# A change to a kernel

A Trainium2 kernel in Tile. Each change is traced through the code before it is run; then its result is given, and at the end why.

## The inputs

From the reference program:

~~~python
D_MODEL = 1024
BATCH = 1
SEQ = 256
DEPTH = 2
DEC_BATCH = 8
DEC_SEQ = 4
PAST_LEN = 1024
PAGE_SIZE = 128
N_BRANCH = 4
BRANCH_W = D_MODEL // 4
NORM_EPS = 1e-6
A_BLOCKS = 4
A_BLOCK_W = BRANCH_W // A_BLOCKS
A_CONV_W = 4
A_C = 8.0
B_HEAD = 64
B_HEADS = BRANCH_W // B_HEAD
B_DECAY_LORA = 64
B_AAA_LORA = 64
B_GATE_LORA = 128
B_GN_EPS = 64e-5
B_SPLITS = (BRANCH_W, BRANCH_W, BRANCH_W, B_DECAY_LORA, B_AAA_LORA, B_GATE_LORA)
B_COLS = BRANCH_W * 3 + B_DECAY_LORA + B_AAA_LORA + B_GATE_LORA
C_HEADS = 4
C_EXPAND = 128
C_VDIM = BRANCH_W // C_HEADS
C_FDIM = C_HEADS * C_EXPAND
C_CHUNK = 64
D_HEADS = 4
D_HEAD = BRANCH_W // D_HEADS
D_PATTERNS = ((128, 1), (512, 4), (2048, 16))
D_WIN_MAX = 2048
D_QBLOCK = 128
ROPE_THETA = 10000.0
NEG_INF = -1e30
D_FF = 3 * D_MODEL
FFN_CONV_W = 3
N_IN = 2 * BRANCH_W + B_COLS + 2 * C_FDIM + 5 * BRANCH_W + N_BRANCH * D_MODEL
kernel_name = 'hybrid_rglru_rwkv7_hgrn2_dilated_step'
~~~

The reference program's inputs, by name, type and shape:

~~~text
x_prompt: float32 [1, 256, 1024]
x_sample: float32 [8, 4, 1024]
state_a_h: float32 [2, 8, 256]
state_a_conv: float32 [2, 8, 3, 256]
state_b_wkv: float32 [2, 8, 4, 64, 64]
state_b_shift: float32 [2, 8, 1024]
state_c_s: float32 [2, 8, 4, 128, 64]
cache_d_k: float32 [2, 8, 1024, 4, 64]
cache_d_v: float32 [2, 8, 1024, 4, 64]
state_ffn_conv: float32 [2, 8, 2, 3072]
norm1_g: float32 [2, 1024]
w_in: float32 [2, 1024, 7936]
a_conv_w: float32 [2, 4, 256]
a_conv_b: float32 [2, 256]
a_gx_w: float32 [2, 4, 64, 64]
a_gx_b: float32 [2, 256]
a_ga_w: float32 [2, 4, 64, 64]
a_ga_b: float32 [2, 256]
a_lambda: float32 [2, 256]
b_mu: float32 [2, 1024]
b_w0: float32 [2, 256]
b_w2: float32 [2, 64, 256]
b_a0: float32 [2, 256]
b_a2: float32 [2, 64, 256]
b_g2: float32 [2, 128, 256]
b_k_k: float32 [2, 256]
b_k_a: float32 [2, 256]
b_r_k: float32 [2, 4, 64]
b_ln_w: float32 [2, 256]
b_ln_b: float32 [2, 256]
c_lb: float32 [2, 512]
c_norm_g: float32 [2, 64]
w_branch: float32 [2, 4, 256, 1024]
w_out: float32 [2, 1024, 1024]
norm2_g: float32 [2, 1024]
ffn_w_gate: float32 [2, 1024, 3072]
ffn_w_up: float32 [2, 1024, 3072]
ffn_conv_w: float32 [2, 3, 3072]
ffn_conv_b: float32 [2, 3072]
ffn_w_down: float32 [2, 3072, 1024]
final_norm_g: float32 [1024]
~~~

## The kernel

This version passes the check below. Parts that the changes do not touch are left out, as marked.

~~~python
from contextlib import ExitStack
import numpy as np
import concourse.bass as bass
import concourse.tile as tile
from concourse import mybir
from concourse._compat import with_exitstack
F32 = mybir.dt.float32
F32R = mybir.dt.float32r
U8 = mybir.dt.uint8
AF = mybir.ActivationFunctionType
ALU = mybir.AluOpType
AX = mybir.AxisListType
PSUM = bass.MemoryType.PSUM
ADD, SUB, MUL, MAX = ALU.add, ALU.subtract, ALU.mult, ALU.max
P = 128
DM = 1024
KT = DM // P
TP = 256
NB = 8
TS = 4
NS = NB * TS
N = TP + NS
L = 2
# ... lines 24 to 54 left out
def _constants():
    c = np.zeros((P, NCST), np.float32)
    more = {}
# ... lines 58 to 77 left out
    rb, rt = i // 16, i % 4
    pos = np.concatenate([dkeys(), 1024 + np.arange(NS) % TS])
    own = np.concatenate([np.full(640, -1), np.arange(NS) // TS])
# ... lines 81 to 105 left out
    same = s // TS == t // TS
# ... lines 107 to 110 left out
    putm("sdg", s == t)
    return {"cst": c, "msk": m, **{k: v.astype(np.float32) for k, v in more.items()}}
def dkeys():
# ... lines 114 to 124 stand in the diff
        "D": (4, 5, 6, 7, 8, 9)}
ORDER = "pA pB pC g0 g2 pD g1 g3"
@with_exitstack
def trunk(ctx, tc, I, O):
    nc = tc.nc
    V, G, S = nc.vector, nc.gpsimd, nc.scalar
# ... lines 131 to 137 left out
    def R(shape, tag, dt=F32):
        size, bufs = TAGS[tag]
        assert int(np.prod(shape[1:])) * 4 <= size, (shape, tag)
        return sb.tile(shape, dt, name=nm(tag), tag=tag, bufs=bufs)
    def T(tag, w=N, dt=F32):
        return R([P, w], tag, dt)
    def X(tag):
# ... lines 145 to 152 stand in the diff
        S.activation(o, i, f, **kw)
    def lnexp():
        load = tc.keep_in_program_order(S.preload_act_table_set("natural_log_exp_and_others"))
        return tc.issue_after(load.ins)
    def tt(e, o, a, b, op):
        e.tensor_tensor(o, a, b, op)
# ... lines 159 to 165 left out
    def bc(ap, axis, shape):
        return ap.unsqueeze(axis).to_broadcast(shape)
# ... lines 168 to 174 left out
    for dst, src, k in ((x, I["xT"], 0), (early, I["w1"][0, 2], 0), (x, I["xT"], 2), (x, I["xT"], 4),
                        (early, I["w1"][0, 2], 4), (x, I["xT"], 6)):
# ... lines 177 to 194 left out
    def C(name, a=0, b=None):
        w = dict(CONSTS)[name]
        return cst[:, COFF[name] + a:COFF[name] + (w if b is None else b)]
    def M(name):
        return msk[:, MOFF[name]:MOFF[name] + dict(MASKS)[name]]
    def Mn(name, n):
        return bc(M(name), 1, [P, n, dict(MASKS)[name]])
    ident = C("ident")
    blk = cp.tile([P, 2, P], F32R, name="blk")
    bones, cent = blk[:, 0], blk[:, 1]
# ... lines 205 to 260 left out
    def chunk(src, raw=None):
# ... lines 262 to 281 left out
    def split(tags, src, scale=None, eng=None):
# ... lines 283 to 290 left out
    def exact(o, m, src, tag, eng=None):
        h, lo = split(tag, src, eng=eng)
        mm(o, m, h, stop=False)
        mm(o, m, lo, start=False)
# ... lines 295 to 317 left out
    def first_norm():
# ... lines 319 to 329 left out
        def squares(k):
# ... lines 331 to 333 left out
            late = pin(V.tensor_tensor(q, q, q2, ADD))
# ... lines 335 to 351 left out
        pin(S.activation(r, p, AF.Ln, scale=1.0 / DM, bias=eps))
# ... lines 353 to 356 left out
    def need(cols, j):
        while j not in cols:
            yield "wait"
        return cols.pop(j)
    def rows(h):
        return slice(64 * (h % 2), 64 * (h % 2) + 64)
    def hr(h):
        return slice(NS * h, NS * h + NS)
    def branch_a(l, cols, rs, ys):
        st = R([P, 2, NB, 4], "sm")
# ... lines 367 to 391 left out
        for i in range(2):
            e = ex[i]
            xc = T("a", w)
# ... lines 395 to 404 stand in the diff
            a, tn = e[:, 0:w], T("a", w)
            act(tn, ga, AF.Tanh, scale=dcol(l, "sp", i), bias=dcol(l, "sp", i))
            act(a, ga, AF.Exp, scale=dcol(l, "sn", i), bias=dcol(l, "sn", i))
            stt(gx, gx, 1.0, xc, ADD, MUL)
# ... lines 409 to 412 left out
        for xc, gx, ga, a, tn in st2:
            act(ga, ga, AF.Ln)
        for xc, gx, ga, a, tn in st2:
            act(ga, ga, AF.Exp, scale=-0.5)
        for i, (xc, gx, ga, a, tn) in enumerate(st2):
# ... lines 418 to 434 left out
        ys[0] = y
    def branch_b(l, cols, rs, ys_, spawn):
        sh = R([P, 8, NB], "sm")
        G.dma_start(sh, I["bsh"][l])
        lora = R([P, 2, 256], "kb")
# ... lines 440 to 442 left out
        for j in (6, 7, 2, 0, 4, 3, 1, 5):
# ... lines 444 to 456 left out
            elif j == 7:
                act(t, t, AF.Tanh, scale=0.5)
# ... lines 459 to 479 stand in the diff
            lc = T("b")
            V.tensor_tensor_scan(lc, C("rst"), lw, 0.0, MUL, ADD)
# ... lines 482 to 490 stand in the diff
        for q in pre:
            act(q[3], q[3], AF.Exp, scale=-0.5, bias=ln2x10)
        for i in range(2):
            lw, ta, lc, kk = pre[i]
            k2 = T("b")
# ... lines 496 to 504 stand in the diff
                if c < 2:
# ... lines 506 to 520 left out
            at.append(lw)
            rt.append(ep)
            bt.append(b)
# ... lines 524 to 545 stand in the diff
            V.copy_predicated(Y, M("sdg"), ones[:, :NS])
            V.copy_predicated(Y, M("s1"), abT)
            V.transpose(Xi, Y)
            for n, mk in enumerate(("sus", "sui", "sui")):
                V.copy_predicated(zs[:, n], M(mk), p[:, (n + 1) * NS:(n + 2) * NS])
# ... lines 551 to 626 stand in the diff
                    for h in range(2):
# ... lines 628 to 635 stand in the diff
                act(ab[r:r + 32, o], p[r:r + 32, :, r:r + 64], AF.Copy)
                act(ab[r + 32:r + 64, o, 0:32], p[r + 32:r + 64, :, r + 32:r + 64], AF.Copy)
            act(abo[0:64, o], p[0:64, :, 64:128], AF.Copy)
        Y4, X4 = (T("b", 256).rearrange("p (a b) -> p a b", a=8) for _ in range(2))
        G.tensor_copy(Y4, bc(C("id4"), 1, [P, 8, 32]))
# ... lines 641 to 682 stand in the diff
        for k in range(4):
            o = slice(32 * k, 32 * k + 32)
# ... lines 685 to 718 stand in the diff
                    mm(p[:, i * P:(i + 1) * P], at[i][:, s], st[:, i], start=i == 0, stop=False)
            for i in range(2):
# ... lines 721 to 745 stand in the diff
                for i in range(2):
                    for h in range(2):
                        act(nst[rows(h), i, hc(h)], p[rows(h), i * 64:i * 64 + 64], AF.Copy,
                            scale=fac[rows(h), 2 * i:2 * i + 1])
            else:
                nst = R([P, 2, 64], "sm")
                for h in range(2):
                    tt(V, nst[rows(h)], p[rows(h), :P].rearrange("p (i v) -> p i v", i=2), st[rows(h), :, hc(h)], ADD)
# ... lines 754 to 787 stand in the diff
        for i in range(2):
# ... lines 789 to 797 stand in the diff
    def branch_c(l, i, cols, rs, ys):
        W2, PW = 2 * N, 2 * TP
        def pr(t, h):
            return t[:, h * TP:(h + 1) * TP]
        def sa(t, h):
            return t[:, PW + h * NS:PW + (h + 1) * NS]
# ... lines 804 to 821 left out
        while len(ys["c1"]) < 2:
            yield "wait"
# ... lines 824 to 835 left out
        for h in range(2):
            V.tensor_tensor_scan(pr(b, h), C("crst", 0, 256), pr(f, h), 0.0, MUL, ADD)
        V.tensor_tensor_scan(b[:, PW:], C("crst", 256, 320), f[:, PW:], 0.0, MUL, ADD)
        yield
# ... lines 840 to 862 stand in the diff
            def bl(t):
                return t[:, :w].rearrange("p (x m) -> p x m", m=2 * m)
            d = f if m in (1, 4, 16) else T("c2", W2)
            tt(G, bl(d), bl(b), bl(b)[:, :, m - 1:m].to_broadcast([P, nb, 2 * m]), SUB)
            lo, hi = bl(d)[:, :, :m], bl(d)[:, :, m:]
            act(lo, lo, AF.Exp, scale=-1.0)
# ... lines 869 to 875 stand in the diff
        for w in (64, TS):
            n = ch(b, w).shape[1]
            tt(G, ch(kh, w), ch(b, w)[:, :, w - 1:w].to_broadcast([P, n, w]), ch(b, w), SUB)
# ... lines 879 to 883 left out
        tt(V, kh, kh, k, MUL)
        tt(V, qh, qh, q, MUL)
        elr = el[:, 0:8].rearrange("p (h c) -> p h c", c=4)
# ... lines 887 to 898 stand in the diff
        G.tensor_copy(ato[64:128, :, 64:P], att[64:128])
# ... lines 900 to 947 stand in the diff
        for h in range(2):
# ... lines 949 to 993 stand in the diff
        act(sq, cg, AF.Tanh, scale=0.5)
        stt(sq, sq, 1.0, cg, ADD, MUL)
        stt(o, o, 0.5, sq, MUL, MUL)
# ... lines 997 to 999 left out
    def branch_d(l, cols, rs, ys, spawn):
        while 2 not in ys:
            yield "wait"
# ... lines 1003 to 1011 left out
        for base in (4, 6):
            p1 = yield from need(cols, base)
            p2 = yield from need(cols, base + 1)
# ... lines 1015 to 1023 left out
        stk = []
        for src in rot:
# ... lines 1026 to 1041 left out
        for j in range(2):
            for h in range(4):
                r = slice(32 * h, 32 * h + 32)
                src = q[j][r, TP:N].rearrange("p (g e t) -> p g e t", e=2, t=TS)
# ... lines 1046 to 1054 left out
        def load_v(n):
            for g in range(4):
                vcs.append(R([P, 5, P], "c2"))
                nc.sync.dma_start(vcs[-1], I["vc"][l, 2 * g + n // 2, :, n % 2])
        load_k(0)
# ... lines 1060 to 1078 stand in the diff
            for n in range(4):
                f, z, j = n == 0, n == 3, n % 2
                ks = [kcs.pop(0) for _ in range(4)]
                for g in range(4):
# ... lines 1083 to 1094 stand in the diff
            stt(e[:, 512:], s1[:, :160], 0.125, dbs[:, 512:], MUL, ADD)
# ... lines 1096 to 1098 left out
            ts(e, e, den, MUL)
# ... lines 1100 to 1116 stand in the diff
                    mm(po[quarter(g), r * TP:(r + 1) * TP], ptn[:NS, quarter(g)], vt[2][:NS], start=r == 0, stop=False)
            for n in range(4):
                vs = [vcs.pop(0) for _ in range(4)]
                for c in range(5):
# ... lines 1121 to 1135 stand in the diff
                    d_ = sv(oo[i]).rearrange("p (g e) t -> p g e t", e=2)
                    for z in range(2):
                        c = 16 * r + 8 * i + 4 * z
# ... lines 1139 to 1145 stand in the diff
                for z, p in enumerate(ps_):
                    mm(p[:, lo:lo + w], qs[rows(z), i, q0:q0 + P], ks_[rows(z), i, :w])
            return ps_
        def softmax(p):
# ... lines 1150 to 1156 left out
            V.reciprocal(den, den)
# ... lines 1158 to 1185 stand in the diff
            yield "wait"
# ... lines 1187 to 1189 left out
        ys[3] = out
    fin = []
    for l in range(L):
        if l == 0:
            u, rs, w_, late = first_norm()
        else:
            u, rs = norm("n1", l)
# ... lines 1197 to 1223 stand in the diff
                prod(o, w, k0 + a, acts[a:a + step], start=a == 0, stop=a + step >= n)
# ... lines 1225 to 1231 stand in the diff
            if (l, j) == (0, 2):
                with tc.issue_after(late[0]), tc.issue_after(late[1]):
                    derive()
        def gates(n):
            ths = []
            for m in range(KT):
# ... lines 1238 to 1240 left out
                tt(V, th, o, rs, MUL)
                act(th, th, AF.Tanh, scale=0.5)
# ... lines 1243 to 1249 stand in the diff
# ... lines 1250 to 1260 left out
        for item in ORDER.split():
# ... lines 1262 to 1270 left out
            elif item[0] == "s":
                for _ in parts[n]:
                    pass
            else:
# ... lines 1275 to 1281 stand in the diff
            act(h, merged[m], AF.Copy, scale=0.5)
            stt(lo, merged[m], 0.5, h, MUL, SUB)
            mg.append((h, lo))
# ... lines 1285 to 1288 left out
        u, rs = norm("n2", l)
        fst = R([P, NF, NB, 2], "kc")
        G.dma_start(fst, I["fst"][l])
        fo = R([P, NF, 1 + NB, 2], "kc")
        hm = []
# ... lines 1294 to 1303 stand in the diff
# ... lines 1304 to 1335 left out
    rs = square_sum()
# ... lines 1337 to 1348 left out
def pack(inp):
# ... lines 1350 to 1358 left out
    cols = np.concatenate([np.arange(512), d0 + perm, d0 + 256 + perm, d0 + 512 + np.arange(256),
# ... lines 1360 to 1362 left out
    pb = a["w_branch"].reshape(L, 4, 2, P, KT, P).transpose(0, 1, 4, 3, 2, 5)
# ... lines 1364 to 1393 left out
    kc = a["cache_d_k"][:, :, keys].reshape(L, NB, 640, 4, 2, 32)
# ... lines 1395 to 1407 left out
    cs = r["c_s_s"].transpose(0, 3, 2, 1, 4)
# ... lines 1409 to 1416 left out
    return tuple(np.ascontiguousarray(o) for o in out)
# ... lines 1418 to 1421 left out
    arrays, I, O = {}, {}, {}
    for name, v in pack(inputs).items():
        arrays[f"in_{name}"] = v
        I[name] = nc.dram_tensor(f"in_{name}", v.shape, mybir.dt.from_np(v.dtype), kind="ExternalInput").ap()
# ... lines 1426 to 1431 left out
~~~

## The check

Each version is built for the chip and then run in the instruction-level simulator with its race detector on. The run must end, and the outputs must be finite and agree with the reference within bounds. A version can fail by a data race, a semaphore race, a deadlock, NaN or inf, wrong values, a read of memory that it has not written, or a refusal by the build. The simulator fills memory that was never written with NaN and refuses most reads of bytes that still belong to an earlier tile. Tile gives a tile its slot at its first write; tiles of one tag take their slots in the order in which the code first writes them, while other ready work may be reordered; a deadlock over slots is found when the kernel is built. The race detector takes semaphore waits and drains, with what follows from them, as order. Queue order serves between TensorE's matmuls and transposes, except in the row-tile case below; on another engine it does not order a compute instruction's write after an earlier compute instruction's read, whatever the distance. It also counts as data races, when nothing orders them, two engines on one PSUM bank and 32-partition quadrant, reads included; two matmuls from different row tiles of one tiling mode into one bank and quadrant; and two Pool instructions in which different Q7 cores both read or both write the same 16 partitions, the cores being counted from each operand's start partition. A wait on an engine's compute instruction covers its earlier compute instructions. Most reads of SBUF or PSUM bytes last written under another tensor's name are refused, padding included.

## Change 1, to the kernel above

~~~diff
--- before.py
+++ after.py
@@ -114,11 +114,10 @@
     p = np.arange(512)
     return np.concatenate([p[p % 16 < 4], np.arange(512, 1024)])
 TAGS = {"w": (4096, 3), "h": (4096, 3), "l": (4096, 3), "th": (1152, 8), "tp": (1152, 24), "y": (1152, 5), "yb": (1152, 4),
-        "tmp": (1152, 4), "rs": (1152, 1), "a": (1280, 10), "b": (1152, 20), "kb": (2048, 10), "c2": (2688, 10), "kc": (2048, 7),
+        "tmp": (1152, 4), "rs": (1152, 1), "a": (1280, 10), "b": (1152, 16), "ar": (2304, 2), "kb": (2048, 10), "c2": (2688, 10), "kc": (2048, 7),
         "sm": (512, 8)}
 BANKS = {"pm": 3, "xb": 2, "xc": 3}
-GAP = {"B": 2, "S": 0, "C": 1, "D": 1, "E": 3}
-STEPS = 4
+VISIT = 22
 PROJ = {"A": (2, 3, 0, 1),
         "B": (16, 17, 12, 10, 14, 13, 11, 15),
         "C": (22, 23, 18, 19, 24, 25, 20, 21, 26, 27, 28, 29),
@@ -145,8 +144,22 @@
         return ps.tile([P, 512], F32, name=nm(tag), tag=tag, bufs=BANKS[tag])
     def fl(t):
         return t.rearrange("p a b -> p (a b)")
+    kind, now, last = ["s"], [0], {"s": None, "v": None, "open": False}
+    def behind(ins, prev):
+        tc.add_manual_dep(ins.ins, prev.ins.name, mybir.DependencyInfo(
+            mybir.DependencyClass.NoSync, mybir.DependencyReason.DATA), reason="order on PE")
     def mm(o, a, b, start=True, stop=True):
-        return nc.tensor.matmul(o, a, b, start=start, stop=stop)
+        ins = nc.tensor.matmul(o, a, b, start=start, stop=stop)
+        if kind[0] == "v":
+            behind(ins, last["v"] if last["open"] else last["s"])
+            last["v"], last["open"] = ins, True
+        elif kind[0] == "s":
+            if last["open"]:
+                behind(ins, last["v"])
+                last["open"] = False
+            last["s"] = ins
+            now[0] += 1
+        return ins
     def tr(o, i):
         nc.tensor.transpose(o, i, ident)
     def act(o, i, f, **kw):
@@ -395,10 +408,10 @@
             ts(xc, e[:, 0:w], pcol(l, "acw", i), MUL, pcol(l, "acb", i), ADD)
             for j in range(1, 4):
                 stt(xc, e[:, j:j + w], pcol(l, "acw", 2 * j + i), xc, MUL, ADD)
+            yield
             pg, pa = X("xc")[:, :w], X("xc")[:, :w]
             mm(pg, gw[:, i], xc)
             mm(pa, gw[:, 2 + i], xc)
-            yield
             gx, ga = T("a", w), T("a", w)
             act(gx, pg, AF.Tanh, scale=0.5, bias=dcol(l, "hgx", i))
             act(ga, pa, AF.Tanh, scale=0.5, bias=dcol(l, "hga", i))
@@ -459,21 +472,23 @@
                 ts(t, t, 0.5, MUL, 0.5, ADD)
         nc.sync.dma_start(O["b_shift"][l], so)
         r, k, v, wa, gl = [cm[0], cm[1]], [cm[2], cm[3]], [cm[4], cm[5]], cm[6], cm[7]
-        at, rt, bt, kt, bv, elast = [], [], [], [], [], []
+        ar, at, rt, bt, kt, bv = [], [], [], [], [], []
         lm = T("sm", 8)
         fac = T("sm", 8)
         els = R([P, 2, NB], "sm")
-        pre = []
+        pre, pwa = [], []
+        yield "v"
         for i in range(2):
             f = slice(i * P, (i + 1) * P)
-            pw, pa = X("xb")[:, :N], X("xb")[:, :N]
-            first = mm(pw, lora[0:64, 0, f], wa[0:64])
-            with tc.issue_after(first.ins):
-                mm(pa, lora[64:128, 0, f], wa[64:128])
+            pwa.append((X("xb")[:, :N], X("xc")[:, :N]))
+            for z, p in enumerate(pwa[i]):
+                mm(p, lora[rows(z), 0, f], wa[rows(z)])
+        for i in range(2):
+            pw, pa = pwa[i]
             kk = T("b")
             act(kk, k[i], AF.Square, scale=pcol(l, "kk", i))
-            yield
-            lw, ta = T("b"), T("b")
+            ar.append(R([P, 2, N], "ar"))
+            lw, ta = ar[i][:, 0], T("b")
             act(lw, pw, AF.Tanh, scale=0.5, bias=dcol(l, "hw0", i))
             act(ta, pa, AF.Tanh, scale=0.5, bias=dcol(l, "ha0", i))
             ts(lw, lw, -WDEC, MUL, -WDEC, ADD)
@@ -482,9 +497,9 @@
             tt(G, lw, lc, lw, SUB)
             pre.append([lw, ta, lc, kk])
         for i in range(2):
+            yield
             pn = X("xb")[:, :N]
-            exact(pn, bones, pre[i][3], "b")
-            yield
+            exact(pn, bones, pre[i][3], "yb")
             ts(pre[i][3], pn, 1e-24, MAX, float(2 ** 20), MUL)
         for q in pre:
             act(q[3], q[3], AF.Ln)
@@ -496,9 +511,9 @@
             stt(kk, k[i], pcol(l, "kk", i), kk, MUL, MUL)
             ts(k2, ta, dcol(l, "ka5", i), MUL, dcol(l, "ka1", i), ADD)
             tt(G, k2, k2, k[i], MUL)
-            b = T("b")
+            b = ta
             stt(b, ta, 1.0, kk, ADD, MUL)
-            ep, em = T("b"), T("b")
+            ep, em = ar[i][:, 1], T("b")
             for c in range(3):
                 s = slice(c * P, c * P + P) if c < 2 else slice(TP, N)
                 kn, kp = {}, {}
@@ -524,22 +539,27 @@
             kt.append(em)
             rk = r[i]
             stt(rk, rk, pcol(l, "rk", i), k2, MUL, MUL)
+            yield
             pb = X("xb")[:, :N]
-            exact(pb, bones, rk, "b")
-            yield
+            exact(pb, bones, rk, "yb")
             tt(V, rk, pb, v[i], MUL)
             bv.append(rk)
         py = [T("b"), T("b")]
         done = []
         def samples():
             sc = slice(TP, N)
+            yield "v"
             p = X("xb")
             for n, (a, q) in enumerate(((bt, at), (kt, at), (bt, rt), (kt, rt))):
                 for h in range(4):
                     mm(p[hr(h), n * NS:(n + 1) * NS], a[h // 2][rows(h), sc], q[h // 2][rows(h), sc])
             for h in range(4):
                 mm(p[hr(h), P:P + 64], v[h // 2][rows(h), sc], ident[rows(h), rows(h)])
-            yield
+            for h in range(4):
+                i, z = h // 2, 64 * (h % 2)
+                one = ident[rows(h), rows(h)]
+                mm(p[z:z + NS, 192 + i * 64:256 + i * 64], bt[i][rows(h), sc], one)
+                mm(p[z + NS:z + 64, 192 + i * 64:256 + i * 64], kt[i][rows(h), sc], one)
             abT, Y, Xi, t1 = (T("sm", NS) for _ in range(4))
             act(abT, p[:, :NS], AF.Copy)
             G.memset(Y, 0.0)
@@ -551,76 +571,72 @@
             stk = T("b", 192)
             vh = stk[:, P:192]
             act(vh, p[:, P:192], AF.Copy)
-            p = X("xb")
-            for h in range(4):
-                i, z = h // 2, 64 * (h % 2)
-                one = ident[rows(h), rows(h)]
-                mm(p[z:z + NS, i * 64:i * 64 + 64], bt[i][rows(h), sc], one)
-                mm(p[z + NS:z + 64, i * 64:i * 64 + 64], kt[i][rows(h), sc], one)
-            act(stk[:, :P], p[:, :P], AF.Copy)
+            act(stk[:, :P], p[:, 192:320], AF.Copy)
             uv = R([P, 2, 64], "sm")
             for h in range(4):
                 z = 64 * (h % 2) + NS
                 G.tensor_copy(uv[z:z + NS, h // 2], vh[hr(h)])
+            yield "v"
             p = X("xb")
             for h in range(4):
                 mm(p[hr(h), :NS], abT[hr(h)], Xi[hr(h)])
-            yield
             act(t1, p[:, :NS], AF.Copy)
+            yield "v"
             p = X("xb")
             for h in range(4):
                 mm(p[hr(h), :NS], t1[hr(h)], Y[hr(h)])
-            yield
             V.copy_predicated(Y, M("s2"), p[:, :NS])
             s0 = [R([P, NB, 64], "kb") for _ in range(2)]
             for i in range(2):
                 nc.sync.dma_start(s0[i], I["bs0"][l, :, i])
             sar = []
             for src in (at, rt):
+                yield "v"
                 p = X("xb")
                 for h in range(4):
                     mm(p[hr(h)], src[h // 2][rows(h), sc], s0[h // 2][rows(h)].rearrange("p b v -> p (b v)"))
-                yield
                 own, t = R([P, NB, 64], "kb"), T("sm", 64)
                 tt(V, own, p.rearrange("p (b v) -> p b v", b=NB), bc(C("vexp"), 2, [P, NB, 64]), MUL)
                 V.tensor_reduce(t, own.rearrange("p b v -> p v b"), AX.X, ADD)
                 sar.append(t)
+                if src is at:
+                    continue
+            yield "v"
             p = X("xb")
             for h in range(4):
                 mm(p[hr(h), :64], zs[hr(h), 0], vh[hr(h)])
-            yield
             rr, u = T("sm", 64), T("sm", 64)
             tt(V, rr, p[:, :64], sar[0], ADD)
+            yield "v"
             p = X("xb")
             for h in range(4):
                 mm(p[hr(h), :64], Y[hr(h)], rr[hr(h)])
-            yield
             act(u, p[:, :64], AF.Copy)
             for h in range(4):
                 z = 64 * (h % 2)
                 G.tensor_copy(uv[z:z + NS, h // 2], u[hr(h)])
+            yield "v"
             for i in range(2):
-                p = X("xb")
+                p = X(("xb", "xc")[i])
                 for n, a in enumerate((vh, sar[1], u)):
                     for h in (2 * i, 2 * i + 1):
                         b = (zs[hr(h), 2], ident[hr(h), hr(h)], zs[hr(h), 1])[n]
                         mm(p[rows(h), :NS], a[hr(h)], b, start=n == 0, stop=n == 2)
                 act(py[i][:, sc], p[:, :NS], AF.Copy)
-            yield
             for i in range(2):
                 ue = R([P, NB, 64], "kb")
                 tt(G, ue, bc(uv[:, i], 1, [P, NB, 64]), bc(C("vexp"), 2, [P, NB, 64]), MUL)
+                yield "v"
                 p = X("xb")
                 for z in range(2):
                     mm(p[rows(z)], stk[rows(z), i * 64:i * 64 + 64], ue[rows(z)].rearrange("p b v -> p (b v)"))
-                yield
                 tt(V, s0[i], p.rearrange("p (b v) -> p b v", b=NB), s0[i], ADD)
                 tt(G, s0[i], s0[i], bc(els[:, i], 2, [P, NB, 64]), MUL)
                 nc.sync.dma_start(O["b_wkv_s"][l, :, i], s0[i])
             done.append(True)
         spawn(samples())
         def scores(a, q):
-            ps_ = [X("xb"), X("xb")]
+            ps_ = [X("xb"), X("xc")]
             for i in range(2):
                 for c in range(2):
                     z, s = 2 * i + c, slice(c * P, c * P + P)
@@ -628,8 +644,8 @@
                         mm(ps_[h][:, z * P:(z + 1) * P], a[i][rows(h), s], q[i][rows(h), s])
             return [p.rearrange("p (a b) -> p a b", a=4) for p in ps_]
         ab, abo = (R([P, 8, 64], "kb") for _ in range(2))
+        yield "v", 30
         sab = scores(bt, at)
-        yield
         for h, p in enumerate(sab):
             o = slice(4 * h, 4 * h + 4)
             for r in (0, 64):
@@ -641,42 +657,44 @@
         V.copy_predicated(Y4, Mn("b1", 8), ab[:, :, 0:32])
         V.transpose(fl(X4), fl(Y4))
         tk = [[None] * 3 for _ in range(2)]
-        for pair in (((0, bt, 0), (0, kt, 1)), ((0, v, 2), (1, v, 2)), ((1, bt, 0), (1, kt, 1))):
-            p = X("xb")
-            for n, (i, src, _) in enumerate(pair):
-                for c in range(2):
-                    tr(p[:, (2 * n + c) * P:(2 * n + c + 1) * P], src[i][:, c * P:(c + 1) * P])
-            yield
-            for n, (i, _, m) in enumerate(pair):
-                tk[i][m] = T("b", 256)
-                act(tk[i][m], p[:, n * TP:(n + 1) * TP], AF.Copy)
+        def token_major():
+            for pair in (((0, v, 2), (1, v, 2)), ((0, bt, 0), (0, kt, 1)), ((1, bt, 0), (1, kt, 1))):
+                yield
+                p = X("xb")
+                for n, (i, src, _) in enumerate(pair):
+                    for c in range(2):
+                        tr(p[:, (2 * n + c) * P:(2 * n + c + 1) * P], src[i][:, c * P:(c + 1) * P])
+                for n, (i, _, m) in enumerate(pair):
+                    tk[i][m] = T("b", 256)
+                    act(tk[i][m], p[:, n * TP:(n + 1) * TP], AF.Copy)
         def blocks(a, b, half=(0, 1), to=None):
             p = X("xb")
             for z in range(8):
                 for r in half:
                     mm(p[rows(r if to is None else to), z * 64:z * 64 + 64], a[rows(r), z], b[rows(r), z])
             return p.rearrange("p (a b) -> p a b", a=8)
-        def quads(a, b, to=(0, 1, 2, 3), src=(0, 1, 2, 3)):
-            p = X("xb")
+        def quads(a, b, to=(0, 1, 2, 3), src=(0, 1, 2, 3), bank="xb"):
+            p = X(bank)
             for z in range(8):
                 for k, o in zip(src, to):
                     k, o = slice(32 * k, 32 * k + 32), slice(32 * o, 32 * o + 32)
                     mm(p[o, z * 32:z * 32 + 32], a[k, z], b[k, z])
             return p[:, :256].rearrange("p (a b) -> p a b", a=8)
         for m in (2, 4, 8, 16):
+            yield "v"
             p = quads(ab[:, :, 0:32], X4)
-            yield
             t1 = R([P, 8, 32], "kb")
             act(t1, p, AF.Copy)
+            yield "v"
             p = quads(Y4, t1)
-            yield
             V.copy_predicated(X4, Mn(f"l{m}", 8), p)
             V.transpose(fl(Y4), fl(X4))
+        spawn(token_major())
         Y, Xi = R([P, 8, 64], "kb"), R([P, 8, 64], "kb")
         G.memset(Y, 0.0)
         G.memset(Xi[0:64], 0.0)
+        yield "v"
         p = quads(ab[:, :, 32:64], X4, (1, 3), (0, 2))
-        yield
         t1 = R([P, 8, 32], "kb")
         for o in (slice(32, 64), slice(96, 128)):
             act(t1[o], p[o], AF.Copy)
@@ -685,34 +703,45 @@
             G.tensor_copy(Y[o, :, 32 * (k % 2):32 * (k % 2) + 32], Y4[o])
             if k < 2:
                 G.tensor_copy(Xi[o, :, 32 * k:32 * k + 32], X4[o])
-        p, p2 = quads(t1, Y4, (0, 2), (1, 3)), quads(Y4, t1, (1,), (1,))
-        yield
+        yield "v"
+        p, p2 = quads(t1, Y4, (0, 2), (1, 3)), quads(Y4, t1, (1,), (1,), "xc")
         act(Y[0:32, :, 32:64], p[0:32], AF.Copy)
         V.tensor_copy(Y[64:96, :, 32:64], p[64:96])
         act(Xi[32:64, :, 0:32], p2[32:64], AF.Copy)
+        yield "v"
         p = blocks(abo, Xi, (0,), 1)
-        yield
         t1, Z = R([P, 8, 64], "kb"), R([P, 8, 64], "kb")
         act(t1[64:128], p[64:128], AF.Copy)
         G.tensor_copy(Z[64:128], Y[64:128])
+        yield "v"
         p = blocks(t1, Y, (1,), 0)
-        yield
         act(Z[0:64], p[0:64], AF.Copy)
         G.memset(Y[64:128], 0.0)
-        zz = [[], []]
-        for a, q, mk in ((kt, at, "us"), (bt, rt, "ui"), (kt, rt, "ui")):
-            pair = scores(a, q)
-            yield
+        zz = [[R([P, 4, P], "kb") for _ in range(3)] for _ in range(2)]
+        for z in zz[0] + zz[1]:
+            G.memset(z, 0.0)
+        yield "v"
+        for h, p in enumerate(scores(bt, rt)):
+            V.copy_predicated(zz[h][1], Mn("ui", 4), p)
+        for i in range(2):
+            yield "v"
+            pair = [X("xb"), X("xc")]
+            for c in range(2):
+                s = slice(c * P, c * P + P)
+                for h in range(2):
+                    mm(pair[h][:, c * TP:(c + 1) * TP], kt[i][rows(h), s], ar[i][rows(h), :, s])
             for h, p in enumerate(pair):
-                z = R([P, 4, P], "kb")
-                G.memset(z, 0.0)
-                V.copy_predicated(z, Mn(mk, 4), p)
-                zz[h].append(z)
+                p = p.rearrange("p (c a b) -> p c a b", c=2, a=2)
+                for m, mk in ((0, "us"), (2, "ui")):
+                    V.copy_predicated(zz[h][m][:, 2 * i:2 * i + 2], Mn(mk, 2), p[:, :, m // 2])
         def hc(h):
             return slice(64 * h, 64 * h + 64)
+        while None in tk[0] + tk[1]:
+            yield "wait"
         st = None
         for c in range(2):
             s = slice(c * P, c * P + P)
+            yield
             p = X("xb")
             if c:
                 for i in range(2):
@@ -721,25 +750,32 @@
                 for h in range(2):
                     mm(p[:, i * P + 64 * h:i * P + 64 * h + 64], zz[h][0][:, 2 * i + c],
                        tk[i][2][:, c * P + 64 * h:c * P + 64 * h + 64], start=c == 0, stop=c == 0 or i + h == 2)
-            yield
             rr = T("b", 256)
             act(rr, p[:, :256], AF.Copy)
+            yield "v"
             p = X("xb")
             for i in range(2):
                 for h in range(2):
                     z, o = 4 * h + 2 * i + c, slice(i * P + 64 * h, i * P + 64 * h + 64)
                     mm(p[0:64, o], Y[:, z], rr[:, o])
                     mm(p[64:128, o], Z[:, z], rr[:, o])
-            yield
             u = R([P, 2, P], "b")
             act(fl(u), p[:, :256], AF.Copy)
-            p = X("xb")
+            yield "v"
+            p, po = X("xb"), X("xc")
             for i in range(2):
                 for m in (1, 0):
                     for h in range(2):
                         o, tc_ = p[rows(h), i * 64:i * 64 + 64], slice(c * P + 64 * h, c * P + 64 * h + 64)
                         mm(o, tk[i][m][:, tc_], tk[i][2][:, tc_] if m else u[:, i, hc(h)], start=m == 1, stop=m == 0)
-            yield
+            for i in range(2):
+                if c:
+                    mm(po[:, i * P:(i + 1) * P], st[:, i], rt[i][:, s], start=True, stop=False)
+                for m in (2, 1):
+                    for h in range(2):
+                        o, tc_ = po[rows(h), i * P:(i + 1) * P], slice(c * P + 64 * h, c * P + 64 * h + 64)
+                        mm(o, tk[i][2][:, tc_] if m == 2 else u[:, i, hc(h)], zz[h][m][:, 2 * i + c],
+                           start=c == 0 and m == 2, stop=m == 1)
             if c == 0:
                 nst = R([P, 2, P], "b")
                 G.memset(nst, 0.0)
@@ -754,34 +790,24 @@
                 for i in range(2):
                     ts(nst[:, i], nst[:, i], fac[:, 2 * i + 1:2 * i + 2], MUL)
                 nc.sync.dma_start(O["b_wkv_p"][l], nst)
-            p = X("xb")
             for i in range(2):
-                if c:
-                    mm(p[:, i * P:(i + 1) * P], st[:, i], rt[i][:, s], start=True, stop=False)
-                for m in (2, 1):
-                    for h in range(2):
-                        o, tc_ = p[rows(h), i * P:(i + 1) * P], slice(c * P + 64 * h, c * P + 64 * h + 64)
-                        mm(o, tk[i][2][:, tc_] if m == 2 else u[:, i, hc(h)], zz[h][m][:, 2 * i + c],
-                           start=c == 0 and m == 2, stop=m == 1)
-            yield
-            for i in range(2):
-                act(py[i][:, s], p[:, i * P:(i + 1) * P], AF.Copy)
+                act(py[i][:, s], po[:, i * P:(i + 1) * P], AF.Copy)
             st = nst
         while not done:
             yield "wait"
         out, sqs = [], []
         for i in range(2):
+            yield
             p = X("xb")[:, :N]
-            exact(p, cent, py[i], "b")
-            yield
+            exact(p, cent, py[i], "yb")
             sq, yc = T("b"), py[i]
             act(sq, p, AF.Square)
             act(yc, p, AF.Copy)
             sqs.append(sq)
         for i in range(2):
+            yield
             p = X("xb")[:, :N]
-            exact(p, bones, sqs[i], "b")
-            yield
+            exact(p, bones, sqs[i], "yb")
             act(sqs[i], p, AF.Ln, scale=1.0 / 64, bias=gneps)
         for sq in sqs:
             act(sq, sq, AF.Exp, scale=-0.5)
@@ -789,9 +815,9 @@
             sq, yc = sqs[i], py[i]
             stt(yc, yc, pcol(l, "lnw", i), sq, MUL, MUL)
             stt(yc, yc, pcol(l, "lnb", i), bv[i], ADD, ADD)
+            yield
             p = X("xb")[:, :N]
             mm(p, lora[:, 1, i * P:(i + 1) * P], gl)
-            yield
             tt(V, yc, yc, p, MUL)
             out.append(split("yb", yc, eng=G))
         ys_[1] = out
@@ -840,23 +866,24 @@
         att = R([P, 4, 64], "kc")
         G.memset(att, 0.0)
         zi = zs[0:64, 3 + i]
-        def level_out(sk, sq, mask, smask):
+        def level_out(*levels):
             p = X("xc")
-            for c in range(2):
-                for h in range(2):
-                    z = 2 * c + h
-                    for r in range(2):
-                        cs = slice(h * TP + c * P + 64 * r, h * TP + c * P + 64 * r + 64)
-                        mm(p[rows(r), z * 64:z * 64 + 64], sk[:, cs], sq[:, cs])
-            yield
-            V.copy_predicated(att, Mn(mask, 4), p[:, :256].rearrange("p (a b) -> p a b", a=4))
-            if smask is not None:
-                p = X("xc")
-                for h in range(2):
-                    mm(p[hr(h), :NS], sa(sk, h), sa(sq, h))
-                yield
-                V.copy_predicated(zi, M(smask)[0:64], p[0:64, :NS])
-        yield from level_out(k, q, "dg", "sdg")
+            for n, (sk, sq, _, smask) in enumerate(levels):
+                for c in range(2):
+                    for h in range(2):
+                        z = 4 * n + 2 * c + h
+                        for r in range(2):
+                            cs = slice(h * TP + c * P + 64 * r, h * TP + c * P + 64 * r + 64)
+                            mm(p[rows(r), z * 64:z * 64 + 64], sk[:, cs], sq[:, cs])
+                if smask is not None:
+                    mm(p[0:64, 256:320], sk[:, PW:], sq[:, PW:])
+            for n, (_, _, mask, smask) in enumerate(levels):
+                V.copy_predicated(att, Mn(mask, 4), p[:, n * 256:(n + 1) * 256].rearrange("p (a b) -> p a b", a=4))
+                if smask is not None:
+                    for h in range(2):
+                        V.copy_predicated(zi[hr(h)], M(smask)[hr(h)], p[hr(h), 256 + NS * h:256 + NS * (h + 1)])
+        yield "v"
+        level_out((k, q, "dg", "sdg"))
         for m in (1, 2, 4, 8, 16, 32):
             w = W2 if m <= 2 else PW
             nb = w // (2 * m)
@@ -869,7 +896,12 @@
             act(hi, hi, AF.Exp)
             tt(V, lo, lo, bl(k)[:, :, :m], MUL)
             tt(V, hi, hi, bl(q)[:, :, m:], MUL)
-            yield from level_out(d, d, f"u{m}", f"s{m}" if m <= 2 else None)
+            level = (d, d, f"u{m}", f"s{m}" if m <= 2 else None)
+            if m in (4, 16):
+                first = level
+                continue
+            yield "v", 30
+            level_out(*([level] if m <= 2 else [first, level]))
         kh, qh = f, T("c2", W2)
         def ch(t, w):
             return (t[:, :PW] if w == 64 else t[:, PW:]).rearrange("p (x m) -> p x m", m=w)
@@ -887,12 +919,12 @@
         els = el[:, 8:24].rearrange("p (h b) -> p h b", h=2)
         def c64(t):
             return t[:, :PW].rearrange("p (h c m) -> p h c m", c=4, m=64)
+        yield "v"
         p = X("xc")
         for c in range(2):
             for h in range(2):
                 z = 2 * c + h
                 mm(p[0:64, z * 64:z * 64 + 64], c64(kh)[:, h, 2 * c], c64(qh)[:, h, 2 * c + 1])
-        yield
         ato = R([P, 4, P], "kc")
         G.memset(ato[64:128, :, 0:64], 0.0)
         G.tensor_copy(ato[0:64, :, 0:64], att[0:64])
@@ -900,48 +932,48 @@
         act(ato[0:64, :, 64:P], p[0:64, :256].rearrange("p (z m) -> p z m", z=4), AF.Copy)
         for t, c, z in ((kh, 0, 1), (qh, 3, 2)):
             tt(G, c64(t)[:, :, c], c64(t)[:, :, c], elr[:, :, z:z + 1].to_broadcast([P, 2, 64]), MUL)
+        yield
         p = X("xc")
         for h in range(2):
             mm(p[:, h * P:(h + 1) * P], kh[:, h * TP:h * TP + P], qh[:, h * TP + P:(h + 1) * TP])
-        yield
         a01 = R([P, 2, P], "kc")
         act(fl(a01), p[:, :256], AF.Copy)
         tt(G, el[:, 24:26], elr[:, :, 2], elr[:, :, 3], MUL)
         tt(G, c64(kh)[:, :, 2], c64(kh)[:, :, 2], elr[:, :, 3:4].to_broadcast([P, 2, 64]), MUL)
         for c in range(2):
             tt(G, c64(kh)[:, :, c], c64(kh)[:, :, c], bc(el[:, 24:26], 2, [P, 2, 64]), MUL)
+        yield
         p = X("xc")
-        for c in range(2):
-            tr(p[:, c * P:(c + 1) * P], v[:, c * P:(c + 1) * P])
-        for h in range(2):
-            mm(p[hr(h), 256:320], v[rows(h), TP:N], ident[rows(h), rows(h)])
-        yield
+        for c in range(3):
+            o = min(c * P, N - P)
+            tr(p[:, c * P:(c + 1) * P], v[:, o:o + P])
         vt = T("a", 320)
         act(vt[:, :256], p[:, :256], AF.Copy)
-        act(vt[0:64, 256:], p[0:64, 256:320], AF.Copy)
+        for h in range(2):
+            act(vt[hr(h), 256:], p[96:128, 256 + 64 * h:320 + 64 * h], AF.Copy)
         vts = vt[0:64, 256:320]
+        yield
         p = X("xc")
         for c in range(2):
             for h in range(2):
                 z = 2 * c + h
                 tr(p[:, z * P:(z + 1) * P], kh[:, h * TP + c * P:h * TP + (c + 1) * P])
-        yield
         kt = R([P, 4, P], "kc")
         act(fl(kt), p, AF.Copy)
+        yield
         p = X("xc")
         for h in range(2):
             for c in range(2):
                 mm(p[:, h * 64:(h + 1) * 64], kt[:, 2 * c + h], vt[:, c * P + h * 64:c * P + (h + 1) * 64],
                    start=c == 0, stop=c == 1)
-        yield
         stp = T("sm", P)
         act(stp, p[:, :P], AF.Copy)
         nc.sync.dma_start(O["c_s_p"][l, :, 2 * i:2 * i + 2].rearrange("p h v -> p (h v)"), stp)
+        yield "v"
         p = X("xc")
         for o_, c, m, start, stop in ((0, 0, ato, True, True), (P, 0, a01, True, False), (P, 1, ato, False, True)):
             for h in range(2):
                 mm(p[rows(h), o_:o_ + P], vt[:, c * P + h * 64:c * P + (h + 1) * 64], m[:, 2 * c + h], start=start, stop=stop)
-        yield
         o = T("a")
         act(o[:, :TP], p[:, :TP], AF.Copy)
         s0 = []
@@ -949,45 +981,47 @@
             t = R([P, NB, 64], "kc")
             nc.sync.dma_start(t, I["cs0"][l, :, 2 * i + h])
             s0.append(t)
+        yield "v"
         p = X("xc")
         for h in range(2):
-            mm(p[hr(h)], sa(qh, h), s0[h].rearrange("p b v -> p (b v)"))
-        yield
+            mm(p[rows(h)], qh[:, PW:], s0[h].rearrange("p b v -> p (b v)"))
         own, so = T("c2", 512).rearrange("p (b v) -> p b v", b=NB), T("sm", 64)
-        tt(V, own[0:64], p[0:64].rearrange("p (b v) -> p b v", b=NB), bc(C("vexp")[0:64], 2, [64, NB, 64]), MUL)
+        for h in range(2):
+            r = slice(96 * h, 96 * h + 32)
+            tt(V, own[hr(h)], p[r].rearrange("p (b v) -> p b v", b=NB), bc(C("vexp")[r], 2, [NS, NB, 64]), MUL)
         V.tensor_reduce(so[0:64], own[0:64].rearrange("p b v -> p v b"), AX.X, ADD)
-        yield
+        yield "v"
         p = X("xc")
         for h in range(2):
             mm(p[rows(h), :NS], vts[hr(h)], zi[hr(h)], start=True, stop=False)
             mm(p[rows(h), :NS], so[hr(h)], ident[hr(h), hr(h)], start=False, stop=True)
+        act(o[:, TP:N], p[:, :NS], AF.Copy)
         yield
-        act(o[:, TP:N], p[:, :NS], AF.Copy)
         p = X("xc")
-        tr(p[0:64, :P], kh[:, PW:])
-        yield
+        tr(p[:, :P], kh[:, W2 - P:])
         kst, vst = R([P, 2, P], "a", F32R), R([P, 2, 64], "sm", F32R)
         for h in range(2):
-            act(kst[0:32, h], p[hr(h), :P], AF.Copy)
-            act(kst[32:64, h], p[hr(h), :P], AF.Copy)
-            tt(V, kst[64:96, h], p[hr(h), :P], kst[0:32, h], SUB)
+            r = slice(64 + NS * h, 64 + NS * (h + 1))
+            act(kst[0:32, h], p[r, :P], AF.Copy)
+            act(kst[32:64, h], p[r, :P], AF.Copy)
+            tt(V, kst[64:96, h], p[r, :P], kst[0:32, h], SUB)
             act(vst[hr(h), h], vts[hr(h)], AF.Copy)
             act(vst[64:96, h], vts[hr(h)], AF.Copy)
             tt(G, vst[hr(1 - h), h], vts[hr(h)], vst[hr(h), h], SUB)
         for h in range(2):
             ve = R([P, NB, 64], "kc", F32R)
             tt(G, ve[0:96], bc(vst[0:96, h], 1, [96, NB, 64]), bc(C("vexp")[0:96], 2, [96, NB, 64]), MUL)
+            yield
             p = X("xc")
             mm(p, kst[0:96, h], ve[0:96].rearrange("p b v -> p (b v)"))
-            yield
             tt(G, s0[h], s0[h], bc(els[:, h], 2, [P, NB, 64]), MUL)
             tt(V, s0[h], s0[h], p.rearrange("p (b v) -> p b v", b=NB), ADD)
             nc.sync.dma_start(O["c_s_s"][l, :, 2 * i + h], s0[h])
         sq = T("a")
         act(sq, o, AF.Square)
+        yield
         p = X("xc")[:, :N]
         exact(p, bones, sq, "a")
-        yield
         act(sq, p, AF.Ln, scale=1.0 / 64, bias=eps)
         act(sq, sq, AF.Exp, scale=-0.5)
         stt(o, o, pcol(l, "cng", i), sq, MUL, MUL)
@@ -1060,19 +1094,23 @@
         load_k(1)
         vt = []
         for c in range(3):
-            w = P if c < 2 else NS
+            o = min(c * P, N - P)
+            yield
             p = X("xc")
             for i in range(2):
-                tr(p[:w, i * P:(i + 1) * P], v[i][:, c * P:c * P + w])
-            yield
+                tr(p[:, i * P:(i + 1) * P], v[i][:, o:o + P])
             t = T("a", 256)
-            act(t[:w], p[:w, :256], AF.Copy)
+            if c < 2:
+                act(t, p[:, :256], AF.Copy)
+            else:
+                act(t[:NS], p[96:128, :256], AF.Copy)
             vt.append(t)
         oo = [T("a") for _ in range(2)]
         done = []
         def samples():
             while 1 not in ys:
                 yield "wait"
+            yield "v"
             s0, s1 = X("xb"), X("xb")
             def quarter(g):
                 return slice(32 * g, 32 * g + 32)
@@ -1083,12 +1121,12 @@
                     mm(s0[quarter(g)], qb[:, j, 2 * g + n // 2], ks[g][:, 0:512], start=f, stop=z)
                 for g in range(4):
                     mm(s1[quarter(g), 0:P], qb[:, j, 2 * g + n // 2], ks[g][:, 512:640], start=f, stop=z)
-                yield
                 if n < 2:
                     load_k(n + 2)
+                if n == 1:
+                    yield "v", 48
             for j in range(2):
                 mm(s1[:, P:P + NS], qn[:, j], k[j][:, TP:N], start=j == 0, stop=j == 1)
-            yield
             e, den, nmx = T("c2", 672), T("sm", 1), T("sm", 1)
             load_v(0)
             stt(e[:, :512], s0, 0.125, dbs[:, :512], MUL, ADD)
@@ -1100,17 +1138,18 @@
             pt = R([P, 5, P], "c2")
             load_v(1)
             ptn = T("sm", P)
+            yield None, 48
             p = X("xb")
             for c in range(4):
                 tr(p[:, c * P:(c + 1) * P], e[:, c * P:(c + 1) * P])
+            act(fl(pt[:, 0:4]), p, AF.Copy)
             yield
-            act(fl(pt[:, 0:4]), p, AF.Copy)
             p = X("xb")
             tr(p[:, 0:P], e[:, 512:640])
-            tr(p[:NS, P:2 * P], e[:, 640:672])
-            yield
+            tr(p[:, P:2 * P], e[:, 544:672])
             act(pt[:, 4], p[:, 0:P], AF.Copy)
-            act(ptn[:NS], p[:NS, P:2 * P], AF.Copy)
+            act(ptn[:NS], p[96:128, P:2 * P], AF.Copy)
+            yield "v"
             po = X("xb")
             for r in range(2):
                 for g in range(4):
@@ -1121,15 +1160,16 @@
                     for g in range(4):
                         mm(po[quarter(g), n * P:(n + 1) * P], pt[:, c, quarter(g)], vs[g][:, c],
                            start=False, stop=n == 3 and c == 4)
-                yield
                 if n < 2:
                     load_v(n + 2)
+                if n == 1:
+                    yield "v", 48
             o = T("c2", 512)
             act(o, po, AF.Copy)
+            yield
             p = X("xb")
             for n in range(4):
                 tr(p[:, n * P:(n + 1) * P], o[:, n * P:(n + 1) * P])
-            yield
             for i in range(2):
                 for r in range(2):
                     s_ = p[:, (2 * r + i) * P:(2 * r + i + 1) * P].rearrange("p (g c) -> p g c", c=32)
@@ -1139,7 +1179,6 @@
                         V.tensor_copy(d_[rows(z), :, r], s_[rows(z), :, c:c + 4])
             done.append(True)
         spawn(samples())
-        y = X("xc").rearrange("p (i t) -> p i t", i=2)
         def scores(i):
             ps_ = [X("xc")[:, :384] for _ in range(2)]
             for lo, q0, w in ((0, 0, P), (P, P, TP)):
@@ -1158,28 +1197,27 @@
             for n, er in parts:
                 ts(er, er, den[:, n:n + 1], MUL)
             return e
-        p = scores(0)
-        yield
+        yield "v"
+        p, y = scores(0), None
         for i in range(2):
             es = [softmax(q_) for q_ in p]
-            yield
+            yield None, 36
             pes = [X("xc") for _ in range(2)]
             for e, pe in zip(es, pes):
                 for n in range(3):
                     tr(pe[:, n * P:(n + 1) * P], e[:, n])
-            yield
             ts_ = []
             for pe in pes:
                 ts_.append(R([P, 3, P], "kc"))
                 act(fl(ts_[-1]), pe[:, :384], AF.Copy)
+            yield "v"
             if i == 0:
                 p = scores(1)
-            yield
+                y = X("xc").rearrange("p (i t) -> p i t", i=2)
             for o_, c, n in ((0, 0, 0), (P, 0, 1), (P, 1, 2)):
                 for z, t in enumerate(ts_):
                     mm(y[rows(z), i, o_:o_ + P], vt[c][:, (2 * i + z) * 64:(2 * i + z + 1) * 64], t[:, n],
                        start=n < 2, stop=n != 1)
-        yield
         for i in range(2):
             act(oo[i][:, :TP], y[:, i], AF.Copy)
         while not done:
@@ -1197,27 +1235,35 @@
         merged = []
         cols, ys = {}, {}
         mixers = []
-        mixers += [["A", branch_a(l, cols, rs, ys), 2, 0, 0],
-                   ["B", branch_b(l, cols, rs, ys, lambda g: mixers.insert(0, ["S", g, GAP["S"], 0, 0])), GAP["B"], 0, 0]]
-        mixers += [["C", branch_c(l, i, cols, rs, ys), GAP["C"], 0, 0] for i in range(2)]
-        mixers += [["D", branch_d(l, cols, rs, ys, lambda g: mixers.append(["E", g, GAP["E"], 0, 0])), GAP["D"], 0, 0]]
-        slot = [0]
-        def mix(many=STEPS):
-            done = 0
+        mixers += [[branch_a(l, cols, rs, ys), 0, "wait"],
+                   [branch_b(l, cols, rs, ys, lambda g: mixers.insert(0, [g, 0, "wait"])), 0, "wait"]]
+        mixers += [[branch_c(l, i, cols, rs, ys), 0, "wait"] for i in range(2)]
+        mixers += [[branch_d(l, cols, rs, ys, lambda g: mixers.append([g, 0, "wait"])), 0, "wait"]]
+        visited = [0]
+        def steps(which):
             for x in list(mixers):
-                if x[3] > slot[0]:
+                if x[1] > now[0] or (x[2] == "v") != (which == "v"):
                     continue
-                x[4] += 1
+                kind[0] = which
                 try:
-                    state = next(x[1])
-                    if state != "wait":
-                        x[3] = slot[0] + x[2]
-                        done += 1
+                    state = next(x[0])
                 except StopIteration:
                     mixers.remove(x)
-                if done == many:
-                    break
-            slot[0] += 1
+                    continue
+                finally:
+                    kind[0] = "s"
+                gap = 0
+                if state != "wait":
+                    state, gap = state if isinstance(state, tuple) else (state, 0)
+                    gap = max(gap, 18 if state == "v" else 9)
+                x[1], x[2] = now[0] + gap, state
+        def mix(idle=False):
+            steps("f")
+            if idle or now[0] - visited[0] >= VISIT:
+                visited[0] = now[0]
+                steps("v")
+            if idle:
+                now[0] += 9
         def unit(o, w, k0, acts, step=3):
             n = len(acts)
             for a in range(0, n, step):
@@ -1225,7 +1271,7 @@
                 mix()
         def proj(j):
             while len(cols) > 1:
-                mix()
+                mix(True)
             o = PM()
             unit(o, w_ if (l, j) == (0, 2) else chunk(I["w1"][l, j]), 0, u)
             cols[j] = o
@@ -1243,7 +1289,7 @@
                 ths.append(th)
             yield
             while n not in ys:
-                mix()
+                mix(True)
             y = ys[n]
             for m in range(KT):
                 if m % 4 == 0:
@@ -1275,7 +1321,7 @@
                 for _ in gates(int(n)):
                     pass
         while mixers:
-            mix()
+            mix(True)
         mg = []
         for m in range(KT):
             h, lo = T("tp", dt=F32R), T("tp", dt=F32R)
@@ -1294,10 +1340,10 @@
         w = 304
         def hparts():
             n = len(hm)
-            if n < 10:
+            if n < 8:
                 return T("b", dt=F32R), T("b", dt=F32R)
             if n < 19:
-                t = R([P, 2, N], "c2", F32R)
+                t = R([P, 2, N], "ar" if n < 10 else "c2", F32R)
                 return t[:, 0], t[:, 1]
             return T("kb", dt=F32R), T("kb", dt=F32R)
         for j in range(NF):
~~~

### Trace

1. Hunks, in order.
- TAGS: "b" 20→16 slots, new "ar" (2304 B, 2 slots); `VISIT = 22` replaces GAP/STEPS.
- `mm` gains NoSync edges via `behind`; `tr` unchanged.
- branch_a: `yield` moved before the "xc" banks.
- branch_b head: `pw` in "xb", `pa` in "xc"; `lw`, `ep` are halves of `ar[i]`; `b = ta`; `exact` scratch "b"→"yb".
- B samples: bt/kt transposes merged into the first "xb" bank at columns 192:320; yields moved; `py` banks "xb"/"xc".
- B `scores` uses "xb"+"xc"; `token_major` spawned; `quads` gains `bank`; `zz` allocated up front; new matmul reading `ar[i][rows(h), :, s]`; `po` in "xc".
- branch_c: `level_out` takes two levels per bank; 128-wide transposes; `own` read from `p[r]`; `kst` from `p[64+..]`.
- branch_d: 128-wide transposes, yields moved, `y` allocated after `scores(1)`.
- Driver: `steps`/`mix(idle)`; `hparts` uses "ar" for n = 8, 9.

2. Space. "b" frees 4×1152 = 4608 B and "ar" adds 2×2304 = 4608 B, so SBUF is unchanged. `R([P, 2, N], "ar")` is 576×4 = 2304 ≤ 2304. BANKS stays 3+2+3 = 8. `hparts`: n 0..7 take 16 "b" slots, n 8, 9 take the 2 "ar" slots, n 10..18 take 9 of 10 "c2". The counts match TAGS.

3. `behind`. Is `prev` ever None? `last["s"]` is set by any `mm` of kind "s". A mixer only runs a "v" segment after `yield "v"`, which follows `need(cols, j)`, so `proj` matmuls have been traced. Edges always point to earlier-traced instructions. Matmuls of kind "f" get no edge. The bodies of `prod` and `PM` are left out.

4. Does the merged first bank in B samples change row-tile behaviour? The Trainium skill, PSUM page, states that different row tiles may not write one bank at the same time, while different column tiles may. The bank's writers by (row start, quadrant):
- scores and `v` matmuls: h0 (0, q0), h1 (64, q1), h2 (0, q2), h3 (64, q3); tile 64×32.
- moved matmuls, `z = 64*(h%2)`: h0 `p[0:32]` (row 0, q0), `p[32:64]` (row 0, q1); h1 `p[64:96]` (row 64, q2), `p[96:128]` (row 64, q3); h2, h3 repeat these at columns 256:320.
In q1, `mm(p[hr(1), P:P+64], v[0][64:128, sc], ...)` comes from row tile 64 and `mm(p[32:64, 192:256], kt[0][0:64, sc], one)` comes from row tile 0. In q2, h2 (row 0) meets `bt[0][64:128]` (row 64). All have K = 64, M = 32, the same tiling mode, in the same tile `p`. Before the change, a second `p = X("xb")` held these matmuls, where each quadrant had one row tile; that line is removed. Between the two loops there is no `yield`, no read of `p` and no wait of PE on PE. The new matmuls read `bt`, `kt`, `ident`, already read by the preceding ones. The `behind` edge is NoSync, queue order only, which the check does not accept across row tiles. The columns are disjoint (128:192 against 192:256), but the rule is per bank and quadrant. Nothing printed orders the pair: a bank conflict on every schedule, in layer 0.

5. Flags in that bank. Every matmul has start=True and nothing accumulates; the Trainium skill, PSUM page, says `first_mm` clears bits and leaves data. `act(stk[:, :P], p[:, 192:320])` reads all 128 partitions, written for i = 0, 1. Values agree with the old layout.

6. `py` in samples: `mm(p[rows(h), :NS], a[hr(h)], ...)`, h = 0 is row 0 into q0-1, h = 1 row 32 into q2-3; i = 1 goes to "xc". One row tile per quadrant. `pwa` puts rows 0 and 64 in separate banks, as do `scores` and `pair`. `p2` (row 32→q1) sits in "xc", apart from `p` (row 32→q0, row 96→q2). No further conflict here.

7. New `pair` matmul: the moving operand is `ar[i][rows(h), :, s]`, 2×128 = 256 columns, into `c*TP:(c+1)*TP`. Half 0 is at (`lw`), half 1 is rt (`ep`). `p[:, :, 0]` goes to `zz[h][0]` with "us", `p[:, :, 1]` to `zz[h][2]` with "ui", at `2*i:2*i+2` = index 2i+c. This equals the old (kt,at) and (kt,rt). `zz[h][1]` gets (bt,rt). All are memset first. The writes of `ep` are in omitted lines.

8. `b = ta`: `ts(k2, ta, ...)` reads `ta` before `stt(b, ta, ...)` overwrites it; Tile tracks the tile. Later uses of `ta` in lines 506–520 are left out.

9. `po`: c = 0 starts at m = 2 per half; i = 1's start clears i = 0's bits after that group stopped. c = 1 starts with the full-width `st` matmul. It reads `st` before `st = nst`. Same order as the removed block, so the values hold.

10. `level_out`. With `smask`, `mm(p[0:64, 256:320], sk[:, PW:], sq[:, PW:])` is 64×64; `p[hr(h), 256+32h:...]` takes the diagonal blocks. It is only called with one level, so columns 256:320 do not meet n = 1. Pairs (4,8), (16,32): m = 4 uses `f`, m = 8 a new "c2" tile; `f` is rewritten at m = 16 after the paired call is traced. All matmuls are K = 128 from row 0.

11. Transposes. c = 2: o = 160, source columns 160:288, samples 256:288 land on partitions 96:128, matching `p[96:128, 256+64h:...]`. `kh[:, 448:576]`: samples 512:576 land on 64:128, matching `r`. `e[:, 544:672]`: 640:672 land on 96:128. `own`: h = 1 needs rows 64+32 = 96:128, `r = 96:128`; "vexp" contents are left out, but branch_b already uses it per 32 partitions.

12. Slots. "yb" (4): `exact` scratch is consumed by two matmuls; at the end `out` takes 4 after the scratch is released. "xc" in branch_d: `scores(1)` takes 2 banks and `y` the third, after `pes` were copied out. B now draws on "xc" beside C, each reading its bank before the next `yield`; D holds `p` across `yield None, 36` only after `softmax` has read it. "b" at 16: cm 8 (if that tag, omitted), ta, lc, kk, k2, em, py, stk, Y4, X4, six `tk` deferred until after Y4's loop. The peak cannot be formed from printed lines. A slot deadlock is possible but not shown.

13. Weighing. The index changes of steps 7–11 close. A slot deadlock at build (step 12) is possible only. The row-tile conflict of step 4 follows from printed lines and is schedule-independent. Forecast: the build succeeds and the race detector reports the PSUM bank conflict in branch_b's first samples bank.

Verdict before the run: it fails with a data race (chance of passing: 13 in 100).

### Result

The version failed with a data race.

~~~text
PsumBankConflict: PSUM bank conflict (core 0): PE WRITE(xb179_1038) and the earlier PE WRITE(xb179_1038) both use PSUM bank 6, partitions 32-63, and nothing orders them: the earlier instruction is PE instruction #442 and engine PE is only synchronized with PE instructions through #404. PSUM collision: two Tensor Engine matmuls from different row tiles (stationary operands at SBUF partitions 64 and 0, tiling mode 64x32) write the same PSUM bank quadrant (partitions 32-63 and 32-63) without ordering. The PE array runs different row tiles of one tiling mode concurrently; on trn2 this is NRT error 1004 (PSUM_COLLISION) at 4 or more fp32 columns per matmul and silently wrong sums at 1-2 columns.
Prior Instruction I-1056 :  PE Matmult out=[dt.float32@xb179_1038_set+16512:[[512, 32], [1, 64]]] in=[dt.float32@cst_66_set+53824:[[840, 64], [1, 64]], dt.float32@b107_643_set+18688:[[288, 64], [1, 32]]] start_tensor_calc=True stop_tensor_calc=True tile_size=(64, 32) tile_position=(64, 32) 
Current Instruction I-1060 :  PE Matmult out=[dt.float32@xb179_1038_set+16576:[[512, 32], [1, 64]]] in=[dt.float32@cst_66_set:[[840, 64], [1, 64]], dt.float32@b158_905_set+256:[[288, 64], [1, 32]]] start_tensor_calc=True stop_tensor_calc=True tile_size=(64, 32) tile_position=(0, 32) 
~~~

## Trying a fix

Step 4 found this fault: xb179_1038 is the samples' first bank; I-1056 reads rows 64 (`v`, h = 1) and I-1060 rows 0, both into partitions 32-63. The moved `bt`/`kt` products need another bank, where each quadrant has one row tile; "xc" follows the change's other pairs.

~~~diff
--- before.py
+++ after.py
@@ -556,9 +556,10 @@
             for h in range(4):
                 mm(p[hr(h), P:P + 64], v[h // 2][rows(h), sc], ident[rows(h), rows(h)])
+            pk = X("xc")
             for h in range(4):
                 i, z = h // 2, 64 * (h % 2)
                 one = ident[rows(h), rows(h)]
-                mm(p[z:z + NS, 192 + i * 64:256 + i * 64], bt[i][rows(h), sc], one)
-                mm(p[z + NS:z + 64, 192 + i * 64:256 + i * 64], kt[i][rows(h), sc], one)
+                mm(pk[z:z + NS, i * 64:i * 64 + 64], bt[i][rows(h), sc], one)
+                mm(pk[z + NS:z + 64, i * 64:i * 64 + 64], kt[i][rows(h), sc], one)
             abT, Y, Xi, t1 = (T("sm", NS) for _ in range(4))
             act(abT, p[:, :NS], AF.Copy)
@@ -572,5 +573,5 @@
             vh = stk[:, P:192]
             act(vh, p[:, P:192], AF.Copy)
-            act(stk[:, :P], p[:, 192:320], AF.Copy)
+            act(stk[:, :P], pk[:, :P], AF.Copy)
             uv = R([P, 2, 64], "sm")
             for h in range(4):
~~~

In `pk` quadrants 0 and 1 are written only from row tile 0, and 2 and 3 only from row tile 64; `p` keeps its earlier one tile per quadrant. Bank totals stay 8. The samples take one more "xc" bank, but it is read in the same segment, and branch_d's `y` holds one of three. What remains is a second fault that the early stop hid, or a slot deadlock when the patched version is built, though the build already got past scheduling once. Chance of passing: 77 in 100.

The patched version passed the check.

The pass confirms that a bank of its own for the bt/kt matmuls removes the reported conflict, and that the patched version has no slot deadlock, which the forecast feared; the patched version was not run on a chip. The patch cures the fault, since row tiles 0 and 64 no longer share a quadrant of either bank. It gives up the merge into one bank and takes an "xc" bank instead.

## Why change 1 failed

The rule comes from the message and the Trainium skill, page "PSUM — Partial Sum Buffer": different row tiles of one tiling mode may not write one bank and quadrant unsynchronized, even in disjoint columns. Before the change the separate bank protected these lines, as its partitions 0-63 came from row 0 and 64-127 from row 64. At 64 columns per matmul, an overlap on trn2 raises error 1004, so a chip can be harmed too (not run).

The trace in hindsight. Step 4 decided it, and the run bore it out. The slot deadlock left open in steps 12 and 13 is settled: the failing version was built and ran, and the patched version passed with "b" at 16. The second clash in step 4, on partitions 64-95, is not reported; the patch removes it as well. Steps 3, 7, 8, 11 and 12 rested partly on left-out lines (`prod`, `PM`, the writes of `ep`, later uses of `ta`, "vexp", the tag of `cm`); the patched version keeps their changed lines, apart from the added "xc" bank, and passed the simulator check.

To carry over. When matmuls with K below 128 are merged into a PSUM bank that others already write, list the operand start partition and the output quadrant of every matmul in that bank. Two row tiles of one tiling mode that write one quadrant of it conflict even in disjoint columns, unless a wait or an explicit drain orders them; a NoSync ordering edge is neither.
